# A change to a kernel

A Trainium2 kernel in raw Bass. Each change is traced through the code before it is run; then its result is given, and at the end why.

## The inputs

From the reference program:

~~~python
D_MODEL = 1024
BATCH = 1
SEQ = 256
DEPTH = 2
A_HEADS = 4
A_QK_DIM = 64
A_V_DIM = 2 * A_QK_DIM
A_QK_COLS = A_HEADS * 2 * A_QK_DIM
A_WIDTH = A_HEADS * A_V_DIM
ROPE_THETA = 500000.0
ROPE_DIM = A_QK_DIM // 4
Q_BLOCK = 128
NEG_INF = -1e30
C_WIDTH = 512
CONV_WIDTH = 3
R_HEADS = 4
R_QK_DIM = 64
R_V_DIM = 2 * R_QK_DIM
R_QK_COLS = R_HEADS * R_QK_DIM
R_WIDTH = R_HEADS * R_V_DIM
R_CHUNK = 128
RET_THETA = 10000.0
N_BRANCH = 3
BRANCH_WIDTH = 512
EPS = 1e-6
SPLIT_SIZES = (A_QK_COLS, A_QK_COLS, A_WIDTH, A_WIDTH,
               C_WIDTH, C_WIDTH, C_WIDTH, C_WIDTH,
               R_QK_COLS, R_QK_COLS, R_WIDTH, R_WIDTH,
               N_BRANCH * D_MODEL)
IN_COLS = sum(SPLIT_SIZES)
FOX_HEADS = 8
FOX_HEAD_DIM = 64
MLA_HEADS = 8
MLA_Q_RANK = 256
MLA_KV_RANK = 128
MLA_NOPE_DIM = 64
MLA_ROPE_DIM = 32
MLA_V_DIM = 64
ROPE_THETA_2 = 10000.0
DN_HEADS = 8
DN_HEAD_DIM = 64
DN_CONV_WIDTH = 4
DN_CHUNK = 64
D_FF = 2816
NORM_EPS = 1e-6
N_IN = sum(IN_WIDTHS)
def setup_inputs(seed=0):
    out = dict(first_inputs(seed))
    for name, value in second_inputs(seed + 1).items():
        if name != "x":
            out[name + "_2"] = value
    return out
def setup_inputs(seed=0):
    import zlib
    import numpy as np
    out = dict(_drawn_inputs(seed))
    spreads = {}
    factors = {'attn_lambda': 2.945,
     'attn_subln_g': 99.177,
     'final_norm_g': 124.15,
     'b_gate_2': 8.209,
     'mla_q_norm_2': 35.2,
     'ffn1_norm_2': 3.762,
     'fox_b_f_2': 41.784,
     'dn_o_norm_2': 24.822,
     'ffn2_norm_2': 3.876,
     'mix_norm_2': 3.025,
     'mla_kv_norm_2': 8.0,
     'dn_a_log_2': 2.771,
     'w_br_fox_2': 6.742}
    for name, (base, spread) in spreads.items():
        noise = np.random.default_rng([zlib.crc32(name.encode()), seed]).standard_normal(out[name].shape)
        drawn = base * np.exp(spread * noise) if base else spread * noise
        out[name] = jnp.asarray(drawn.astype(out[name].dtype))
    for name, factor in factors.items():
        out[name] = (out[name] * factor).astype(out[name].dtype)
    return out
~~~

## The kernel

This version passes the check below. Parts that the changes do not touch are left out, as marked.

~~~python
import math
from contextlib import ExitStack
import numpy as np
import concourse.bass as bass
from concourse import mybir
from concourse.alu_op_type import AluOpType as ALU
F32 = mybir.dt.float32
F32R = mybir.dt.float32r
I32 = mybir.dt.int32
ACT = mybir.ActivationFunctionType
X = mybir.AxisListType.X
P = 128
SEQ = 256
# ... lines 14 to 18 left out
NEG = -1e30
A_HEADS, A_QK, A_V, A_ROT = 4, 64, 128, 16
R_HEADS, R_QK, R_V = 4, 64, 128
# ... lines 22 to 24 left out
FOX_H, MLA_H, DN_H, HD = 8, 8, 8, 64
M_QR, M_KVR, M_ROPE, M_QK = 256, 128, 32, 96
IN2 = 7096
CHUNK = 64
# ... lines 29 to 156 left out
def mixed(engine, splits=()):
    chains = {**chains2(), "W": splits}
    left = {c: iter([s for s in steps if takes(engine, s)]) for c, steps in chains.items()}
    out = [next(left[c]) for c in MIX[engine]]
    assert all(next(rest, None) is None for rest in left.values()), engine
# ... lines 162 to 164 left out
def banks_of(blk, step):
# ... lines 166 to 175 left out
        return [4, 5, 6, 7] if step[2] == 0 else []
    if k == "wo":
        return [4, 5, 6, 7] if step[1] == 0 else []
    if blk == 1:
# ... lines 180 to 186 stand in the diff
def piece_of(blk, step):
    k = step[0]
    if k in ("d", "dh"):
        return ("in", step[1])
# ... lines 191 to 205 left out
class Plan:
    def __init__(self, blk, before, mixed_, after):
# ... lines 208 to 229 left out
        at = {s: i for i, s in enumerate(steps)}
# ... lines 231 to 247 left out
        def before_in(ring, p):
            same = [q for q in ring if ring[q] == ring[p]]
# ... lines 250 to 293 left out
    for n, L in enumerate(LAYERS):
# ... lines 295 to 311 left out
def shape_constants():
    f = np.float32
    i, j = np.arange(P)[:, None], np.arange(P)[None, :]
    cols, at = [], {}
    def add(name, a):
        a = np.asarray(a, np.float64).astype(f).reshape(P, -1)
        at[name] = (sum(c.shape[1] for c in cols), a.shape[1])
# ... lines 319 to 328 stand in the diff
    add("ones", np.ones((P, P)))
    log_g = np.log(1.0 - 2.0 ** (-5.0 - np.arange(R_HEADS)))
    add("inv_freq", np.tile((10000.0 ** (-np.arange(M_ROPE // 2) / (M_ROPE // 2))).astype(f), (P, 1)))
    add("minus_half", np.full((P, 16), -0.5))
    add("eps", np.full((P, 8), EPS))
    shared = sum(c.shape[1] for c in cols)
    add("ret_decay", np.stack([np.where(j >= i, np.exp(np.maximum(j - i, 0) * g), 0.0) for g in log_g], 1))
# ... lines 336 to 362 left out
def build(nc, a, out):
    stack = ExitStack()
    with stack:
# ... lines 366 to 371 left out
        def v(ap, **kw):
            names = list(kw)
            return ap.rearrange("p (%s) -> p %s" % (" ".join(names), " ".join(names)),
                                **{n: kw[n] for n in names[:-1]})
# ... lines 376 to 378 left out
        scratch = sb("scratch", SCRATCH)
        const_1 = scratch[:, SCRATCH - ONCE:SCRATCH]
        def cst(name):
            o, n = CONST_AT[name]
            return const[:, o:o + n] if o < SHARED else const_1[:, o - SHARED:o - SHARED + n]
        ident = cst("ident")
# ... lines 385 to 418 left out
            def take(self, **kw):
                n = math.prod(kw.values())
                assert self.at + n <= self.size, (self.at, n, self.size)
                view = self.memory[:, self.at:self.at + n]
                self.at += n
                return v(view, **kw) if len(kw) > 1 else view
        def par_(L, name, n, table):
# ... lines 426 to 434 left out
        after_conv = Room(scratch, r.at, conv_from)
# ... lines 436 to 443 left out
        attention_end = r.at
        d_tok = r.take(t=TT, s=3, n=512)
        d_kb = r.take(t=TT, n=512)
# ... lines 447 to 453 stand in the diff
        both = r.take(w=2, h=8, n=SEQ)
        mqkT = both
        fox = Room(scratch, r.at, r.at - 4096)
        mv = r.take(t=TT, n=512)
        fqT = fox.take(j=4, n=SEQ)
        fkT = fox.take(j=4, n=SEQ)
        fv = fox.take(t=TT, n=512)
# ... lines 461 to 471 stand in the diff
        d_u, d_o = d_kb, d_cross
        g = Room(gates_, 3 * KD * SEQ)
        mraw = g.take(t=TT, n=440)
# ... lines 475 to 495 left out
        gc_rows = small.take(t=TT, n=P)
# ... lines 497 to 548 left out
        def bank_pair(L, step, n):
            b = PLANS[L[0]].uses[step][0][0]
            return v(banks[b // 2][:, :], b=2, n=512)[:, :, 0:n]
# ... lines 552 to 563 left out
        def filled(L, step, j=0):
            b, n = PLANS[L[0]].uses[step][j]
            return filled_[b](L, n + 1)
        def drained(L, step, j=0):
            b, n = PLANS[L[0]].uses[step][j]
            return drained_[b](L, n + 1)
        def bank_of(L, step, j=0):
            return bank[PLANS[L[0]].uses[step][j][0]]
        def fills(L, step, j=0):
            return filled_[PLANS[L[0]].uses[step][j][0]].sem
        def drains(L, step, j=0):
            return drained_[PLANS[L[0]].uses[step][j][0]].sem
# ... lines 576 to 679 left out
        inv2_done = Signal("inv2_done", 0, 4)
# ... lines 681 to 728 left out
        def _(sp):
            sp.dma_start(const[:, :], a["consts"][:, 0:SHARED]).then_inc(setup_const.sem, 16)
            sp.dma_start(const_1, a["consts"][:, SHARED:SHARED + ONCE]).then_inc(setup_const.sem, 16)
            for i, (names, n) in enumerate(((ROWS1, NR1), (ROWS2, NR2))):
                at = 0
                for name, rows in names:
                    src = a[name]
                    if len(src.shape) == 3:
                        src = src.rearrange("l w c -> l (w c)")
# ... lines 738 to 741 left out
            def load(L, piece):
                blk, l = L
                for name, row, tiles, col, n, to, width in dmas_of(blk, piece):
                    src = a[name]
                    if name == "w_branch":
                        src = src.rearrange("l b r c -> l (b r) c")
                    src = of_layer(src, l)[row:row + tiles * P, col:col + n].rearrange("(k p) c -> p k c", p=P)
# ... lines 749 to 779 left out
        def _(pe):
            seen = set()
            def claim(L, step, j=0):
                b, n = PLANS[L[0]].uses[step][j]
                sem, value = drained_[b](L, n)
                if value:
                    pe.wait_ge(sem, value)
                return bank[b]
# ... lines 788 to 792 left out
            def stand_alone():
                pe.sem_inc(waits_met, 1)
# ... lines 795 to 812 left out
            def turn(out_, in_):
                n = in_.shape[0]
                return pe.transpose(out_, in_, ident[0:n, 0:n])
# ... lines 816 to 849 left out
            def branch(L, i, jp):
                step = ("br", i, jp)
                if L[0] == 0:
                    if i == 1:
                        src = cT
                        if jp == 0:
                            pe.wait_ge(*c_done(L, 2))
                    else:
                        src = aT if i == 0 else rT
                        if jp == 0:
                            pe.wait_ge(*drained(L, ("FT", "diff", TT - 1) if i == 0 else ("RFT", TT - 1)))
                else:
                    src = (fox_T, mla_T, dn_T)[i]
# ... lines 863 to 898 left out
            def scores(L, kind, u):
# ... lines 900 to 909 left out
                accs = [claim(L, ("S", kind, u), c) for c in range(2)]
# ... lines 911 to 915 left out
                for c in range(2):
                    acc = accs[c]
                    rows = slice(64 * c, 64 * c + 64)
# ... lines 919 to 981 left out
            def r_inner(L, t):
                pe.wait_ge(*drained(L, ("RT", t)))
                for par_h in range(2):
                    acc = claim(L, ("RI", t), par_h)
                    rows = slice(64 * par_h, 64 * par_h + 64)
# ... lines 987 to 989 left out
                    mm.then_inc(fills(L, ("RI", t), par_h), 1)
            def r_state_(L):
# ... lines 992 to 995 left out
                for h in range(R_HEADS):
                    rows = slice(64 * (h % 2), 64 * (h % 2) + 64)
                    mm = pe.matmul(acc[rows, (h // 2) * P:(h // 2 + 1) * P], kz[:, h * R_QK:(h + 1) * R_QK],
                                   rv[:, 0, h * P:(h + 1) * P], start=True, stop=True)
                mm.then_inc(fills(L, ("RK",)), 1)
            def r_values(L, t):
# ... lines 1002 to 1010 left out
                mm.then_inc(fills(L, ("RV", t)), 1)
            def r_cross_(L):
                pe.wait_ge(*drained(L, ("RK",)))
                for par_h in range(2):
                    acc = claim(L, ("RC",), par_h)
                    rows = slice(64 * par_h, 64 * par_h + 64)
# ... lines 1017 to 1019 left out
                    mm.then_inc(fills(L, ("RC",), par_h), 1)
# ... lines 1021 to 1023 left out
            def gate_up(L, f, j):
# ... lines 1025 to 1032 left out
                mm.then_inc(fills(L, ("gu", f, j)), 1)
# ... lines 1034 to 1051 left out
            def down_last(L, f, i):
# ... lines 1053 to 1055 left out
                down_quarter(L, f, DOWNS - 1, i, (0, 1)).then_inc(fills(L, ("dn", f, 0), i), 1)
            def fox_decays(L):
# ... lines 1058 to 1062 left out
                pe.matmul(acc[0:8, P:SEQ], log_f[:, 1], tri, start=False, stop=True)\
                  .then_inc(fills(L, ("FC",)), 1)
            def latents_turned(L, t):
# ... lines 1066 to 1069 left out
                mm.then_inc(fills(L, ("MC", t)), 1)
            def up(L, t, i):
# ... lines 1072 to 1084 left out
                mm.then_inc(fills(L, ("u", t, i)), 1)
            def mla_turned(L, t, w, half_):
                step = ("MT", t, w, half_)
                acc = claim(L, step)
                pe.wait_ge(*m_roped(L, t + 1))
                for i in range(4):
                    c = (4 * half_ + i) * M_QK
                    mm = turn(acc[0:M_QK, i * P:(i + 1) * P], mqk[:, w, t, c:c + M_QK])
                mm.then_inc(fills(L, step), 1)
            def heads(g):
# ... lines 1095 to 1100 stand in the diff
                pe.wait_ge(*conv2_done(L, 2 * s + 2))
                for i in range(4):
                    mm = turn(acc[:, i * P:(i + 1) * P], conv_y[:, s, i, t * P:(t + 1) * P])
                mm.then_inc(fills(L, step), 1)
            def d_decays(L):
                acc = claim(L, ("DG",))
                pe.wait_ge(*small_done(L, 1))
                same = cst("same_chunk")
                for t in range(TT):
                    g, o = dgate[:, t], 160 * t
                    pe.matmul(acc[:, o:o + 8], cst("tri_chunk"), g, start=True, stop=True)
                    pe.matmul(acc[:, o + 8:o + 16], same, g, start=True, stop=True)
                    for c in range(2):
                        pe.matmul(acc[:, o + 16 + 8 * c:o + 24 + 8 * c],
                                  same[:, 64 * c:64 * c + 1].to_broadcast([P, P]), g, start=True, stop=True)
                    mm = pe.matmul(acc[0:8, o + 32:o + 32 + P], g, cst("tri_chunk"), start=True, stop=True)
                mm.then_inc(fills(L, ("DG",)), 1)
            def d_rows(L, t, g):
# ... lines 1119 to 1126 stand in the diff
                acc = claim(L, step)
                pe.wait_ge(*kn_done(L, t + 1))
                for n, src in enumerate(((d_tok[:, t, 0], d_tok[:, t, 1]), (d_kb[:, t],))[part]):
                    for pl in range(2):
                        at_ = (2 * g + pl) * P
                        mm = turn(at(acc, 2 * n + pl), src[:, at_:at_ + P])
                mm.then_inc(fills(L, step), 1)
            def d_products(L, name, t, g):
                step, u = (name, t, g), 2 * t + g
# ... lines 1136 to 1194 stand in the diff
                if c == 0:
                    pe.wait_ge(*drained(L, ("W", t, 1)))
                if (t, c) == (0, 0):
                    pe.wait_ge(*state_zero(L, 1))
                rows = slice(64 * c, 64 * c + 64)
                stand_alone()
                for o, src in ((0, d_wT), (256, d_qT)):
                    for pr in range(4):
                        for par_ in range(2):
# ... lines 1204 to 1207 left out
                            if (o, pr) == (256, 3):
                                mm.then_inc(fills(L, ("X1", t, c), par_), 1)
            def d_x3(L, t, c):
                acc = claim(L, ("X3", t, c))
                pe.wait_ge(*kw_done(L, 2 * t + 2))
                rows = slice(64 * c, 64 * c + 64)
                stand_alone()
                for h in range(DN_H):
                    of = slice(64 * (h % 2), 64 * (h % 2) + 64)
                    mm = pe.matmul(at(acc, h // 2, HD)[of], at(d_tok[rows, t, 1], h, HD), at(d_tok[rows, t, 0], h, HD),
                                   start=True, stop=True)
                mm.then_inc(fills(L, ("X3", t, c)), 1)
            def d_in(L, t):
                acc = claim(L, ("IN", t))
                pe.wait_ge(*drained(L, ("X1", t, 1)))
# ... lines 1223 to 1230 stand in the diff
                four_turned(L, ("DFT", t), dz[:, t])
            parts = {
                "norm": norm, "d": d, "br": branch, "wo": wo, "wl": wo_last, "S": scores, "T": probabilities_turned,
                "V": values, "FT": result_turned, "AT": a_turned, "RT": r_turned, "RI": r_inner,
# ... lines 1235 to 1241 left out
            for b in range(8):
                pe.sem_inc(filled_[b].sem, PLANS[0].per_layer[b])
# ... lines 1244 to 1252 left out
        def _(act):
            def copy(o, i):
                return act.activation(o, i, ACT.Copy)
# ... lines 1256 to 1260 left out
            def norm(L, m, t, h):
                act.wait_ge(*drained(L, ("norm", m, t, h)))
                part = 4 * h, 4 * h + 4, t * P, (t + 1) * P
                copy(quarter_of(h_high, *part), quarter_of(hT, *part)).then_inc(x_high.sem, 1)
            def split_weights(L, piece):
# ... lines 1266 to 1274 left out
                copy(ring_high[:, to:to + SLOT], ring[:, at:at + SLOT]).then_inc(w_high.sem, 1)
            def split_hidden(L, f, j):
                act.wait_ge(*drained(L, ("gu", f, j)))
                copy(hid_high[:, j % HID], hid[:, j % HID]).then_inc(hid_hi_done.sem, 1)
            def split_merged(L, jp):
                act.wait_ge(*summed(L, jp + 1))
                copy(h_high[:, 2 * jp:2 * jp + 2, :], merged[:, 2 * jp:2 * jp + 2, :]).then_inc(m_high.sem, 1)
            def read(L, step, o, rows=slice(0, P), n=None, j=0):
                act.wait_ge(*filled(L, step, j))
                src = bank_of(L, step, j)[rows, 0:n if n else math.prod(o.shape[1:])]
                if len(o.shape) == 3:
                    src = v(src, a=o.shape[1], b=o.shape[2])
                copy(o, src).then_inc(drains(L, step, j), 1)
            def tanh_half(L, step, n_done, done, o):
                act.wait_ge(*filled(L, step))
                act.activation(o, bank_of(L, step)[:, :], ACT.Tanh, scale=0.5).then_inc(done.sem, 1)
# ... lines 1291 to 1294 left out
            def d1(L, o):
# ... lines 1296 to 1312 left out
                elif n >= 11:
                    i, j = (n - 11) // 2, ((n - 11) % 2) * 4 + 2 * part
                    act.wait_ge(*filled(L, step))
                    act.activation(gates[:, i, j:j + 2, :], v(bank_of(L, step)[:, :], a=2, b=SEQ), ACT.Tanh,
                                   scale=0.5).then_inc(drains(L, step), 1)
            def d2(L, o):
                step, n, part = ("d", o), o // 2, o % 2
                if n == 0:
                    act.wait_ge(*filled(L, step))
                    src = v(bank_of(L, step)[:, :], a=2, b=256)
                    copy(mraw[:, :, 256:440] if part else mraw[:, :, 0:256], src[:, :, 72 * part:256])\
                        .then_inc(drains(L, step), 1)
# ... lines 1325 to 1332 left out
                elif n < 7:
# ... lines 1334 to 1338 left out
                    copy(craw[:, i % 2], v(acc[:, :], a=2, b=SEQ)).then_inc(craw_done.sem, 1)
                    for jj in range(2):
                        col = 3 * 12 + 4 * s + 2 * part + jj
                        ins = act.activation(conv_y[:, s, 2 * part + jj], acc[:, jj * SEQ:(jj + 1) * SEQ],
                                             ACT.Copy, scale=par_(L, "dn_conv_w_2", 48, PAR2)[:, col:col + 1])
                    ins.then_inc(drains(L, step), 1)
# ... lines 1345 to 1348 left out
                else:
# ... lines 1350 to 1356 left out
                    for jj in range(2):
                        col = 8 * i + j + jj
                        ins = act.activation(gates[:, i, j + jj, :], bank_of(L, step)[:, jj * SEQ:(jj + 1) * SEQ],
                                             ACT.Tanh, scale=0.5,
                                             bias=par_(L, "b_gate_2", 24, PAR2)[:, col:col + 1])
                    ins.then_inc(drains(L, step), 1)
# ... lines 1363 to 1398 left out
            def small_values(L):
                act.wait_ge(*z_done(L, 1))
                act_chain(act, act.activation(z_log[:, :, :], z_abs[:, :, :], ACT.Exp, scale=-1.0))
                for t in range(TT):
                    ins = act.activation(beta_t[:, t], mraw[:, t, 424:432], ACT.Tanh, scale=0.5)
# ... lines 1404 to 1406 left out
            def latent_sums(L):
                for t in range(TT):
                    act.activation(m_junk[:, t, 0:M_QR], mraw[:, t, 8:8 + M_QR], ACT.Square, scale=M_QR ** -0.5,
                                   accum_out=m_ss[:, t, 0:1])
                    ins = act.activation(m_junk[:, t, M_QR:M_QR + M_KVR], mraw[:, t, 264:392], ACT.Square, scale=M_KVR ** -0.5,
                                         accum_out=m_ss[:, t, 1:2])
                ins.then_inc(m_ss_done.sem, 1)
            def up(L, t, i):
# ... lines 1415 to 1417 left out
                else:
                    act.wait_ge(*filled(L, step))
                    src = v(bank_of(L, step)[:, :], a=4, b=P)
                    hs = slice(4 * (i - 2), 4 * (i - 2) + 4)
                    copy(v(mqk[:, 1, t], h=8, n=M_QK)[:, hs, 0:HD], src[:, :, 0:HD])
                    copy(v(mv[:, t], h=8, n=HD)[:, hs, :], src[:, :, HD:P]).then_inc(drains(L, step), 1)
            def mla_turned(L, t, w, h_):
# ... lines 1425 to 1428 left out
                copy(mqkT[0:M_QK, w, 4 * h_:4 * h_ + 4, t * P:(t + 1) * P],
                     v(bank_of(L, step)[0:M_QK, :], a=4, b=P)).then_inc(drains(L, step), 1)
# ... lines 1431 to 1434 left out
            def d_rows(L, t, g):
                act.wait_ge(*arg_done(L, 2 * t + g + 1))
                act.activation(d_decay[:, :, :], d_decay[:, :, :], ACT.Exp).then_inc(decay_done.sem, 1)
            def d_turned(L, t, g, part):
                step, u = ("DX", t, g, part), 2 * t + g
                act.wait_ge(*filled(L, step))
                acc = bank_of(L, step)
                if part == 0:
                    copy(d_kT, acc[:, 256:512])
# ... lines 1444 to 1449 stand in the diff
                "RT": lambda L, t: read(L, ("RT", t), rqkT[:, :, t * P:(t + 1) * P]),
                "RK": lambda L: read(L, ("RK",), r_state[:, :]),
                "RFT": lambda L, t: read(L, ("RFT", t), rT[:, :, t * P:(t + 1) * P]),
            }
            parts2 = splits | {
                "sq": norm_sums, "norm": norm, "d": d2, "S": scores, "T": turned, "V": values, "FT": result, "gu": gate_up,
                "SM": small_values, "SMa": latent_sums, "ct": conv_tanh, "u": up, "MT": mla_turned,
                "DT": lambda L, t, s: read(L, ("DT", t, s), d_tok[:, t, s]),
                "DG": d_decays, "R1": d_rows,
# ... lines 1459 to 1465 stand in the diff
            for name, table, dst, n in (("attn_subln_g", par1, PAR1["subln"], A_V),
                                        ("fox_b_f_2", par2, PAR2["f_bias"], 8),
                                        ("dn_dt_bias_2", par2, PAR2["dt_bias"], 8),
                                        ("dn_a_log_2", par2, PAR2["neg_a"], 8),
                                        ("dn_o_norm_2", par2, PAR2["o_norm"], HD)):
# ... lines 1471 to 1488 left out
        def _(dve):
            def link(ins):
                dve_chain(dve, ins)
            def tt(o, i0, i1, op):
                return dve.tensor_tensor(o, i0, i1, op)
# ... lines 1494 to 1497 left out
            def again(t_, n):
                return t_.unsqueeze(1).to_broadcast([t_.shape[0], n, t_.shape[1]])
# ... lines 1500 to 1507 left out
            def norm(L, m, t, h):
# ... lines 1509 to 1513 left out
                tt(hT[:, 4 * h:4 * h + 4, t * P:(t + 1) * P], v(bank_of(L, step)[:, :], a=4, b=P),
                   over(gain, P), ALU.mult).then_inc(drains(L, step), 1)
# ... lines 1516 to 1538 left out
            def silu2(L, step, done, th_, o):
# ... lines 1540 to 1543 left out
                stt(o, th_, 1.0, y, ALU.add, ALU.mult).then_inc(drains(L, step), 1)
                dve.wait_ge(*drained(L, step))
            def d1(L, o):
                step, n, part = ("d", o), o // 2, o % 2
                if n == 5:
                    silu2(L, step, tanh_done(L, part + 1), th[:, part], columns(az, part))
                    for t in range(TT):
                        o_ = v(az[:, t, 256 * part:256 * part + 256], h=2, n=P)
                        ins = tt(o_, o_, again(par_(L, "subln", A_V, PAR1), 2), ALU.mult)
# ... lines 1553 to 1555 left out
                elif n == 8:
                    dve.wait_ge(*filled(L, step))
                    dve.wait_ge(*drained(L, ("d", 14 + part)))
                    tt(cu[:, 2 * part:2 * part + 2, :], cu[:, 2 * part:2 * part + 2, :],
                       v(bank_of(L, step)[:, :], a=2, b=SEQ), ALU.mult).then_inc(drains(L, step), 1)
# ... lines 1561 to 1563 left out
                    for j in tiles:
                        ins = dve.tensor_scalar(cy[:, j], cu[:, j], w[:, 8 + j:9 + j], None, ALU.mult)
                    link(ins)
                    for back, tap in ((1, 1), (2, 0)):
                        for j in tiles:
                            ins = stt(cy[:, j, back:SEQ], cu[:, j, 0:SEQ - back], w[:, 4 * tap + j:4 * tap + j + 1],
# ... lines 1570 to 1640 left out
            def normed(src, rstd, groups, n, factor, done):
                link(tt(v(src, a=groups, b=n), v(src, a=groups, b=n), over(rstd, n), ALU.mult))
                tt(factor[0], src, factor[1], ALU.mult).then_inc(done.sem, 1)
# ... lines 1644 to 1656 left out
            def r_inner(L, t):
                decay = v(cst("ret_decay"), hh=2, par=2, n=P)
                for p_ in range(2):
                    dve.wait_ge(*filled(L, ("RI", t), p_))
                    tt(v(inner[:, t, p_ * 256:(p_ + 1) * 256], a=2, b=P),
                       v(bank_of(L, ("RI", t), p_)[:, 0:256], a=2, b=P), decay[:, :, p_, :],
                       ALU.mult).then_inc(drains(L, ("RI", t), p_), 1)
            def r_cross_(L):
                xi = v(cst("xi"), hh=2, par=2)
                for p_ in range(2):
                    dve.wait_ge(*filled(L, ("RC",), p_))
                    tt(v(r_cross, hh=2, par=2, n=P)[:, :, p_, :], v(bank_of(L, ("RC",), p_)[:, 0:256], a=2, b=P),
                       over(xi[:, :, p_], P), ALU.mult).then_inc(drains(L, ("RC",), p_), 1)
            def r_values(L, t):
                dve.wait_ge(*filled(L, ("RV", t)))
                acc = bank_of(L, ("RV", t))[:, :]
                if t == 0:
                    dve.tensor_copy(r_o[:, 0], acc).then_inc(drains(L, ("RV", t)), 1)
                else:
                    for p_ in range(2):
                        dve.wait_ge(*drained(L, ("RC",), p_))
                    tt(r_o[:, 1], r_cross, acc, ALU.add).then_inc(drains(L, ("RV", t)), 1)
# ... lines 1679 to 1684 left out
            def gate_up(L, f, j):
# ... lines 1686 to 1691 left out
                tt(hid[:, j % HID], ffn_gate[:, j % 4], acc[:, SEQ:2 * SEQ], ALU.mult).then_inc(drains(L, step), 1)
            def small_values(L):
                for o in range(2):
                    dve.wait_ge(*drained(L, ("d", o)))
                for t in range(TT):
                    tt(z[:, t, 0:8], mraw[:, t, 0:8], par_(L, "f_bias", 8, PAR2), ALU.add)
                    ins = tt(z[:, t, 8:16], mraw[:, t, 432:440], par_(L, "dt_bias", 8, PAR2), ALU.add)
# ... lines 1699 to 1708 left out
            def fox_decays(L):
# ... lines 1710 to 1712 left out
                dve.tensor_scalar(neg_c[0:8], bank_of(L, ("FC",))[0:8, 0:SEQ], -1.0 / FOX_SCALE, None, ALU.mult)\
                   .then_inc(drains(L, ("FC",)), 1)
            def latents(L, t):
# ... lines 1716 to 1718 left out
                tt(cT3[:, :, t * P:(t + 1) * P], v(bank_of(L, step)[:, 0:384], a=3, b=P), over(gain, P),
                   ALU.mult).then_inc(drains(L, step), 1)
            def taps(L, i):
# ... lines 1722 to 1726 left out
                for back in (1, 2, 3):
                    for jj, j in enumerate(tiles):
                        col = (3 - back) * 12 + 4 * s + j
                        ins = stt(conv_y[:, s, j, back:SEQ], craw[:, i % 2, jj, 0:SEQ - back], w[:, col:col + 1],
# ... lines 1731 to 1733 left out
                ins.then_inc(taps_done.sem, 1)
# ... lines 1735 to 1740 left out
            def d2(L, o):
                n, part = o // 2, o % 2
                if n == 7:
                    dve.wait_ge(*tanh_done(L, part + 1))
                    zc = columns(dz, part)
                    stt(zc, zc, 1.0, v(bank_of(L, ("d", o))[:, :], a=2, b=256), ALU.add, ALU.mult)\
                        .then_inc(drains(L, ("d", o)), 1)
                    dve.wait_ge(*drained(L, ("d", o)))
                    for t in range(TT):
                        o_ = v(dz[:, t, 256 * part:256 * part + 256], h=4, n=HD)
# ... lines 1751 to 1757 stand in the diff
                    link(tt(d_o, d_tok[:, t, s], d_tok[:, t, s], ALU.mult))
                    link(dve.reduce_sum(d_ss[:, t, 8 * s:8 * s + 8], v(d_o, a=8, b=HD), X))
                dve.tensor_scalar(d_ss[:, t], d_ss[:, t], 4 * EPS, None, ALU.add).then_inc(l2_var.sem, 1)
            def d_decays(L):
# ... lines 1762 to 1769 left out
                dve.tensor_copy(gc_rows[0:8], acc[0:8, :, 32:32 + P]).then_inc(drains(L, step), 1)
                tt(gc[:, :, 8:16], gc[:, :, 16:24], gc[:, :, 0:8], ALU.subtract).then_inc(dlt_done.sem, 1)
            def d_rows(L, t, g):
                step = ("R1", t, g)
# ... lines 1774 to 1781 stand in the diff
                dve.wait_ge(*l2_rstd(L, t + 1))
                q_, k_ = v(d_tok[:, t, 0], a=8, b=HD), v(d_tok[:, t, 1], a=8, b=HD)
                link(tt(k_, k_, over(d_rs[:, t, 8:16], HD), ALU.mult))
                stt(q_, q_, HD ** -0.5, over(d_rs[:, t, 0:8], HD), ALU.mult, ALU.mult)
                tt(v(d_kb[:, t], a=8, b=HD), k_, over(beta[:, t], HD), ALU.mult).then_inc(kn_done.sem, 1)
            def d_products(L, name, t, g):
                step = (name, t, g)
                for par_ in range(2):
# ... lines 1790 to 1803 stand in the diff
                tt(d_invT, d_invT, grid(bank_of(L, step, 0)), ALU.add).then_inc(drains(L, step, 0), 1)
                tt(d_inv, d_inv, grid(bank_of(L, step, 1)), ALU.add).then_inc(drains(L, step, 1), 1)
            def d_zt(L, t, g):
                dve.wait_ge(*filled(L, ("ZT", t, g)))
                tt(d_invT, d_invT, grid(bank_of(L, ("ZT", t, g))), ALU.add).then_inc(drains(L, ("ZT", t, g)), 1)
            def by_parity(t_, rows):
                return t_[rows].rearrange("p (pr par d) -> p par pr d", par=2, d=HD)
            def d_x1(L, t, c):
# ... lines 1812 to 1815 left out
                rows = slice(64 * c, 64 * c + 64)
                for par_ in range(2):
                    dve.wait_ge(*filled(L, step, par_))
                dve.wait_ge(*drained(L, ("U", t, 1)))
# ... lines 1820 to 1825 left out
                ins = tt(by_parity(d_cross, rows), both_[:, :, 256:512].rearrange("p b (a d) -> p b a d", d=HD),
                         eg_.unsqueeze(3).to_broadcast([64, 2, 4, HD]), ALU.mult)
                ins.then_inc(drains(L, step, 0), 1)
                dve.wait_ge(*drained(L, step, 0))
                dve.sem_inc(drains(L, step, 1), 1)
            def d_x3(L, t, c):
                link(tt(v(d_S1, a=4, b=HD), v(d_S, a=4, b=HD), over(gl[:, t, c], HD), ALU.mult))
                dve.wait_ge(*filled(L, ("X3", t, c)))
                tt(d_S, d_S1, bank_of(L, ("X3", t, c))[:, 0:256], ALU.add).then_inc(drains(L, ("X3", t, c)), 1)
                dve.wait_ge(*drained(L, ("X3", t, c)))
            def d_in(L, t):
                dve.wait_ge(*filled(L, ("IN", t)))
                dve.wait_ge(*drained(L, ("X1", t, 1)))
                tt(d_o, d_cross, bank_of(L, ("IN", t))[:, :], ALU.add).then_inc(drains(L, ("IN", t)), 1)
# ... lines 1840 to 1866 left out
            def setup_link(ins):
                n_link[0] += 1
                ins.then_inc(setup_chain, 1)
# ... lines 1870 to 1883 left out
            for i, turn_ in enumerate((0.25, 0.0)):
# ... lines 1885 to 1893 left out
                ins = dve.tensor_scalar(t_, t_, 3.1415925, -3.1415925, ALU.min, ALU.max)
# ... lines 1895 to 1925 left out
        def _(pool):
            def link(ins):
                pool_chain(pool, ins)
            def tt(o, i0, i1, op):
                return pool.tensor_tensor(o, i0, i1, op)
            def root(var, o, n, done):
                return tt(o, var, neg_half[:, 0:n], ALU.pow).then_inc(done.sem, 1)
            def root_of_x(L, m, t):
# ... lines 1934 to 1937 left out
                else:
                    pool.wait_ge(*var_done(L, 2 * m + t + 1))
                    link(tt(x_rstd[:, one], x_var[:, one], neg_half[:, 0:1], ALU.pow))
                    tt(diag[:, t], ident, x_rstd[:, one].to_broadcast([P, P]), ALU.mult).then_inc(diag_done.sem, 1)
# ... lines 1942 to 1946 left out
            def rope_attention(L, t):
                n = A_ROT // 2
                src = v(aqk[:, t], g=16, d=A_QK)
# ... lines 1950 to 1956 left out
            def rope_retention(L, t):
                n = R_QK // 2
                src = v(rqk[:, t], w=2, h=4, d=R_QK)
# ... lines 1960 to 1969 left out
            def d1(L, o):
# ... lines 1971 to 1975 left out
                elif o == 5:
# ... lines 1977 to 1980 left out
                    tt(v(kz, h=4, d=R_QK), v(rqk[:, 0], w=2, h=4, d=R_QK)[:, 1],
                       cst("zeta").unsqueeze(2).to_broadcast([P, 4, R_QK]), ALU.mult).then_inc(roped.sem, 1)
# ... lines 1983 to 2032 left out
            def d_keys(L, t, g):
                def over(t_):
                    return t_.unsqueeze(2).to_broadcast([P, 4, HD])
                def half(t_):
                    return v(t_[:, 256 * g:256 * g + 256], a=4, b=HD)
# ... lines 2038 to 2044 stand in the diff
                v_ = half(d_tok[:, t, 2])
                tt(v_, v_, over(half_beta[:, t, hs]), ALU.mult)
                pool.wait_ge(*filled(L, ("DX", t, g, 0)))
                k_ = half(d_tok[:, t, 1])
                tt(k_, k_, over(eg[:, t, 8 + 4 * g:12 + 4 * g]), ALU.mult).then_inc(kw_done.sem, 1)
            def level(L, t, b, g):
                if b == 2:
# ... lines 2052 to 2058 stand in the diff
                root(d_ss2[:, 8 * t:8 * t + 8], d_rs2[:, 8 * t:8 * t + 8], 8, dn_rstd)
            parts1 = {"rs": root_of_x, "d": d1, "br": branch, "F": finish, "RF": r_finish}
            parts2 = {"rs": root_of_x, "br": branch, "SMa": small_values, "u": up, "DP": d_stats,
                      "KW": d_keys, "Y": level, "DF": d_finish}
# ... lines 2063 to 2083 left out
~~~

## The check

Each version is built for the chip and then run in the instruction-level simulator with its race detector on. The run must end, and the outputs must be finite and agree with the reference within bounds. A version can fail by a data race, a semaphore race, a deadlock, NaN or inf, wrong values, a read of memory that it has not written, or a refusal by the build. The simulator fills memory that was never written with NaN and refuses most reads of bytes that still belong to an earlier tile. The race detector takes semaphore waits and drains, with what follows from them, as order. Queue order serves between TensorE's matmuls and transposes, except in the row-tile case below; on another engine it does not order a compute instruction's write after an earlier compute instruction's read, whatever the distance. It also counts as data races, when nothing orders them, two engines on one PSUM bank and 32-partition quadrant, reads included; two matmuls from different row tiles of one tiling mode into one bank and quadrant; and two Pool instructions in which different Q7 cores both read or both write the same 16 partitions, the cores being counted from each operand's start partition. A wait on an engine's compute instruction covers its earlier compute instructions. Most reads of SBUF or PSUM bytes last written under another tensor's name are refused, padding included.

## Change 1, to the kernel above

~~~diff
--- before.py
+++ after.py
@@ -180,7 +180,7 @@
         return {"S": [2, 3], "T": [2], "V": [3], "FT": [2], "FC": [2], "MC": [3],
                 "MT": [2 + step[-1]] if k == "MT" else [], "DT": [6 + step[1]] if k == "DT" else [],
                 "DG": [7], "R1": [5], "DX": [4 + step[-1]] if k == "DX" else [], "QK": [4, 5], "K1": [4, 5], "L1": [4],
-                "Y": [5], "Z": [4, 5], "ZT": [4], "W": [5], "U": [4],
+                "Y": [5], "Z": [4, 5], "ZT": [4], "W": [4, 5], "U": [4],
                 "X1": [6, 7], "X3": [6], "IN": [7], "DFT": [6]}.get(k, [])
     return {"AT": [6, 7], "RT": [7], "RI": [4, 5], "RK": [6], "RV": [7], "RC": [4, 5], "S": [4, 5], "T": [6],
             "FT": [6], "RFT": [6], "V": [7]}.get(k, [])
@@ -319,10 +319,12 @@
         cols.append(a)
     add("ident", np.eye(P))
     add("causal", np.concatenate([np.zeros((P, P)), np.where(j > i, NEG, 0.0)], 1))
+    r, q = i % CHUNK, np.arange(CHUNK)[None, :]
     for b in (1, 2, 4, 8, 16, 32):
-        add(f"below{b}", -1.0 * ((i // (2 * b) == j // (2 * b)) & (j % (2 * b) >= b) & (i % (2 * b) < b)))
+        add(f"below{b}", -1.0 * ((r // (2 * b) == q // (2 * b)) & (q % (2 * b) >= b) & (r % (2 * b) < b)))
+    add("decay_mask", np.where(q >= r, 0.0, NEG))
+    add("ident_chunk", 1.0 * (q == r))
     same = i // CHUNK == j // CHUNK
-    add("decay_mask", np.where((j >= i) & same, 0.0, NEG))
     add("tri", 1.0 * (i <= j))
     add("tri_chunk", 1.0 * ((i <= j) & same))
     add("same_chunk", 1.0 * same)
@@ -447,7 +449,7 @@
         d_w = r.take(n=256)
         d_qT = r.take(u=3, n=256)
         d_wT = r.take(u=3, n=256)
-        d_QK = r.take(u=3, h=4, n=P)
+        d_QK = r.take(u=3, h=4, n=CHUNK)
         d_S = r.take(n=256)
         d_S1 = r.take(n=256)
         d_cross = r.take(n=512)
@@ -461,11 +463,11 @@
         neg_c = fox.take(n=SEQ)
         dn_T = v(scratch[:, r.at - 5120:r.at - 4096], j=4, n=SEQ)
         br_tmp2 = v(at_sc[:, :, :, :].rearrange("p u c n -> p (u c n)"), u=2, n=512)
-        d_decay = after_conv.take(h=4, n=P)
-        d_M = after_conv.take(h=4, n=P)
-        d_inv = after_conv.take(h=4, n=P)
-        d_invT = after_conv.take(h=4, n=P)
-        d_Y = after_conv.take(h=4, n=P)
+        d_decay = after_conv.take(h=4, n=CHUNK)
+        d_M = after_conv.take(h=4, n=CHUNK)
+        d_inv = after_conv.take(h=4, n=CHUNK)
+        d_invT = after_conv.take(h=4, n=CHUNK)
+        d_Y = after_conv.take(h=4, n=CHUNK)
         d_kT = after_conv.take(n=256)
         d_kbT = after_conv.take(n=256)
         d_C = d_decay
@@ -1095,6 +1097,7 @@
                 return [4 * g + 2 * pl + par_ for par_ in range(2) for pl in range(2)]
             def at(acc, n, width=P):
                 return acc[:, n * width:(n + 1) * width]
+            chunks = [slice(CHUNK * c, CHUNK * c + CHUNK) for c in range(2)]
             def d_tokens(L, t, s):
                 step = ("DT", t, s)
                 acc = claim(L, step)
@@ -1119,8 +1122,9 @@
                 acc = claim(L, ("R1", t, g))
                 pe.wait_ge(*drained(L, ("DG",)))
                 for n, h in enumerate(heads(g)):
-                    mm = pe.matmul(at(acc, n), ident[0:8, h:h + 1].to_broadcast([8, P]),
-                                   gc_rows[0:8, t, :], start=True, stop=True)
+                    for rows in chunks:
+                        mm = pe.matmul(at(acc, n, HD)[rows], ident[0:8, h:h + 1].to_broadcast([8, CHUNK]),
+                                       gc_rows[0:8, t, rows], start=True, stop=True)
                 mm.then_inc(fills(L, ("R1", t, g)), 1)
             def d_turned(L, t, g, part):
                 step = ("DX", t, g, part)
@@ -1136,59 +1140,57 @@
                 accs = [claim(L, step, par_) for par_ in range(2)]
                 src = d_qT[:, u % 3] if name == "QK" else d_kbT
                 for pl in range(2):
-                    for par_ in range(2):
-                        rows = slice(64 * par_, 64 * par_ + 64)
-                        mm = pe.matmul(at(accs[par_], pl), at(d_kT, pl)[rows], at(src, pl)[rows],
-                                       start=True, stop=True)
-                        if pl == 1:
-                            mm.then_inc(fills(L, step, par_), 1)
+                    for chunk in chunks:
+                        for par_ in range(2):
+                            rows = slice(64 * par_, 64 * par_ + 64)
+                            mm = pe.matmul(at(accs[par_], pl, HD)[chunk], at(d_kT, pl)[rows, chunk],
+                                           at(src, pl)[rows, chunk], start=True, stop=True)
+                            if pl == 1 and chunk is chunks[1]:
+                                mm.then_inc(fills(L, step, par_), 1)
+            def d_blocks(acc, left, right):
+                for n in range(4):
+                    for chunk in chunks:
+                        mm = pe.matmul(at(acc, n, HD)[chunk], left(n)[chunk], right(n)[chunk], start=True, stop=True)
+                return mm
             def d_first(L, t, g):
                 acc = claim(L, ("L1", t, g))
                 pe.wait_ge(*inv2_done(L, 2 * t + g + 1))
-                for n in range(4):
-                    mm = turn(at(acc, n), d_invT[:, n])
-                mm.then_inc(fills(L, ("L1", t, g)), 1)
+                d_blocks(acc, lambda n: d_invT[:, n], lambda n: cst("ident_chunk")).then_inc(fills(L, ("L1", t, g)), 1)
             def d_y(L, t, b, g):
                 acc = claim(L, ("Y", t, b, g))
                 i = (2, 4, 8, 16, 32).index(b)
                 pe.wait_ge(*level_done(L, 5 * (2 * t + g) + i + 1))
                 if b == 2:
                     pe.wait_ge(*drained(L, ("L1", t, g)))
-                for n in range(4):
-                    mm = pe.matmul(at(acc, n), d_C[:, n], d_inv[:, n], start=True, stop=True)
-                mm.then_inc(fills(L, ("Y", t, b, g)), 1)
+                d_blocks(acc, lambda n: d_C[:, n], lambda n: d_inv[:, n]).then_inc(fills(L, ("Y", t, b, g)), 1)
             def d_z(L, t, b, g):
                 step = ("Z", t, b, g)
                 pe.wait_ge(*drained(L, ("Y", t, b, g)))
                 acc = claim(L, step, 0)
-                for n in range(4):
-                    mm = pe.matmul(at(acc, n), d_Y[:, n], d_invT[:, n], start=True, stop=True)
-                mm.then_inc(fills(L, step, 0), 1)
+                d_blocks(acc, lambda n: d_Y[:, n], lambda n: d_invT[:, n]).then_inc(fills(L, step, 0), 1)
                 acc = claim(L, step, 1)
-                for n in range(4):
-                    mm = pe.matmul(at(acc, n), d_invT[:, n], d_Y[:, n], start=True, stop=True)
-                mm.then_inc(fills(L, step, 1), 1)
+                d_blocks(acc, lambda n: d_invT[:, n], lambda n: d_Y[:, n]).then_inc(fills(L, step, 1), 1)
             def d_zt(L, t, g):
                 acc = claim(L, ("ZT", t, g))
                 pe.wait_ge(*drained(L, ("Y", t, 32, g)))
-                for n in range(4):
-                    mm = pe.matmul(at(acc, n), d_Y[:, n], d_invT[:, n], start=True, stop=True)
-                mm.then_inc(fills(L, ("ZT", t, g)), 1)
+                d_blocks(acc, lambda n: d_Y[:, n], lambda n: d_invT[:, n]).then_inc(fills(L, ("ZT", t, g)), 1)
             def d_wt(L, t, g):
-                acc = claim(L, ("W", t, g))
-                pe.wait_ge(*drained(L, ("ZT", t, g)))
+                step = ("W", t, g)
+                accs = [claim(L, step, c) for c in range(2)]
                 pe.wait_ge(*kw_done(L, 2 * t + g + 1))
-                stand_alone()
                 for n, h in enumerate(heads(g)):
                     par_, pl = n // 2, n % 2
-                    mm = pe.matmul(at(acc, pl)[64 * par_:64 * par_ + 64], at(d_w, h - 4 * g, HD), d_invT[:, n],
-                                   start=True, stop=True)
-                mm.then_inc(fills(L, ("W", t, g)), 1)
+                    for c, chunk in enumerate(chunks):
+                        mm = pe.matmul(at(accs[c], pl, HD)[64 * par_:64 * par_ + 64], at(d_w, h - 4 * g, HD)[chunk],
+                                       d_invT[chunk, n], start=True, stop=True)
+                        if n == 3:
+                            mm.then_inc(fills(L, step, c), 1)
             def d_ut(L, t, g):
                 acc = claim(L, ("U", t, g))
                 for n, h in enumerate(heads(g)):
-                    mm = pe.matmul(at(acc, h - 4 * g, HD), d_invT[:, n], at(d_tok[:, t, 2], h, HD),
-                                   start=True, stop=True)
+                    for chunk in chunks:
+                        mm = pe.matmul(at(acc, h - 4 * g, HD)[chunk], d_invT[chunk, n],
+                                       at(d_tok[:, t, 2], h, HD)[chunk], start=True, stop=True)
                 mm.then_inc(fills(L, ("U", t, g)), 1)
             def d_x1(L, t, c):
                 accs = [claim(L, ("X1", t, c), par_) for par_ in range(2)]
@@ -1223,8 +1225,9 @@
                 pe.wait_ge(*drained(L, ("QK", t, 1)))
                 for g in range(2):
                     for n, h in enumerate(heads(g)):
-                        mm = pe.matmul(at(acc, h, HD), d_QK[:, (2 * t + g) % 3, n], at(d_tok[:, t, 0], h, HD),
-                                       start=True, stop=True)
+                        for chunk in chunks:
+                            mm = pe.matmul(at(acc, h, HD)[chunk], d_QK[chunk, (2 * t + g) % 3, n],
+                                           at(d_tok[:, t, 0], h, HD)[chunk], start=True, stop=True)
                 mm.then_inc(fills(L, ("IN", t)), 1)
             def d_result_turned(L, t):
                 pe.wait_ge(*dn_done(L, t + 1))
@@ -1444,6 +1447,14 @@
                     copy(d_qT[:, u % 3], acc[:, 0:256]).then_inc(drains(L, step), 1)
                 else:
                     copy(d_kbT, acc[:, 0:256]).then_inc(drains(L, step), 1)
+            def d_w_turned(L, t, g):
+                step = ("W", t, g)
+                for c in range(2):
+                    act.wait_ge(*filled(L, step, c))
+                copy(d_wT[:, (2 * t + g) % 3].rearrange("p (pl c n) -> p c pl n", pl=2, c=2),
+                     bank_pair(L, step, 128).rearrange("p c (pl n) -> p c pl n", pl=2)).then_inc(drains(L, step, 0), 1)
+                act.wait_ge(*drained(L, step, 0))
+                act.sem_inc(drains(L, step, 1), 1)
             splits = {"split": split_weights, "hs": split_hidden, "ms": split_merged}
             parts1 = splits | {
                 "sq": norm_sums, "norm": norm, "d": d1, "S": scores, "T": turned, "V": values, "FT": result, "AT": a_turned,
@@ -1459,7 +1470,7 @@
                 "DX": d_turned,
                 "L1": lambda L, t, g: read(L, ("L1", t, g), d_inv),
                 "Y": lambda L, t, b, g: read(L, ("Y", t, b, g), d_Y),
-                "W": lambda L, t, g: read(L, ("W", t, g), d_wT[:, (2 * t + g) % 3]),
+                "W": d_w_turned,
                 "U": lambda L, t, g: read(L, ("U", t, g), d_u[:, t, 256 * g:256 * g + 256]),
                 "DFT": lambda L, t: read(L, ("DFT", t), dn_T[:, :, t * P:(t + 1) * P]),
             }
@@ -1751,7 +1762,7 @@
                         ins = tt(o_, o_, again(par_(L, "o_norm", HD, PAR2), 4), ALU.mult)
                     link(ins)
             def grid(acc):
-                return v(acc[:, :], a=4, b=P)
+                return v(acc[:, 0:256], a=4, b=CHUNK)
             def d_stats(L, t):
                 for s in range(2):
                     dve.wait_ge(*drained(L, ("DT", t, s)))
@@ -1774,8 +1785,8 @@
                 dve.wait_ge(*filled(L, step))
                 gc_ = gc[:, t, 4 * g:4 * g + 4].rearrange("p (pl par) -> p par pl", par=2)
                 tt(d_decay.rearrange("p (par pl) n -> p par pl n", par=2),
-                   v(bank_of(L, step)[:, :], par=2, pl=2, n=P),
-                   gc_.unsqueeze(3).to_broadcast([P, 2, 2, P]), ALU.subtract).then_inc(drains(L, step), 1)
+                   v(bank_of(L, step)[:, 0:256], par=2, pl=2, n=CHUNK),
+                   gc_.unsqueeze(3).to_broadcast([P, 2, 2, CHUNK]), ALU.subtract).then_inc(drains(L, step), 1)
                 dve.wait_ge(*drained(L, step))
                 tt(d_decay, d_decay, again(cst("decay_mask"), 4), ALU.add).then_inc(arg_done.sem, 1)
             def d_scaled(L, t):
@@ -1790,14 +1801,14 @@
                     dve.wait_ge(*filled(L, step, par_))
                 dve.wait_ge(*decay_done(L, 2 * t + g + 1))
                 o = d_QK[:, (2 * t + g) % 3] if name == "QK" else d_M
-                ins = tt(o.rearrange("p (a b) n -> p a (b n)", a=2), bank_pair(L, step, 256),
+                ins = tt(o.rearrange("p (a b) n -> p a (b n)", a=2), bank_pair(L, step, 128),
                          d_decay.rearrange("p (a b) n -> p a (b n)", a=2), ALU.mult)
                 ins.then_inc(drains(L, step, 0), 1)
                 dve.wait_ge(*drained(L, step, 0))
                 dve.sem_inc(drains(L, step, 1), 1)
             def d_first(L, t, g):
                 link(tt(d_invT, d_M, again(cst("below1"), 4), ALU.mult))
-                tt(d_invT, d_invT, again(ident, 4), ALU.add).then_inc(inv2_done.sem, 1)
+                tt(d_invT, d_invT, again(cst("ident_chunk"), 4), ALU.add).then_inc(inv2_done.sem, 1)
             def d_z(L, t, b, g):
                 step = ("Z", t, b, g)
                 dve.wait_ge(*filled(L, step, 1))
@@ -2038,7 +2049,8 @@
                 pool.wait_ge(*kn_done(L, t + 1))
                 pool.wait_ge(*eg_done(L, 1))
                 if (t, g) != (0, 0):
-                    pool.wait_ge(*filled(L, ("W", t, 0) if g else ("W", t - 1, 1)))
+                    for c in range(2):
+                        pool.wait_ge(*filled(L, ("W", t, 0) if g else ("W", t - 1, 1), c))
                 hs = slice(4 * g, 4 * g + 4)
                 tt(v(d_w, a=4, b=HD), half(d_kb[:, t]), over(eg[:, t, hs]), ALU.mult)
                 pool.wait_ge(*drained(L, ("DT", t, 2)))
@@ -2052,7 +2064,7 @@
                     pool.wait_ge(*drained(L, ("K1", t, g)))
                 else:
                     pool.wait_ge(*filled(L, ("Y", t, b // 2, g)))
-                tt(d_C, d_M, cst(f"below{b}").unsqueeze(1).to_broadcast([P, 4, P]), ALU.mult)\
+                tt(d_C, d_M, cst(f"below{b}").unsqueeze(1).to_broadcast([P, 4, CHUNK]), ALU.mult)\
                     .then_inc(level_done.sem, 1)
             def d_finish(L, t):
                 pool.wait_ge(*dn_var(L, t + 1))
~~~

### Trace

1. The hunks in order.
- banks_of: W goes from bank [5] to [4, 5].
- Constants: the below masks, decay_mask and the new ident_chunk become 64 wide.
- Buffers: d_QK, d_decay, d_M, d_inv, d_invT and d_Y go from 4x128 to 4x64 columns, so d_kT and d_kbT move down.
- PE: `chunks` is added. R1, QK/K1, L1, Y, Z, ZT, W, U and IN become pairs of matmuls, one per 64-row chunk. L1 becomes a matmul with ident_chunk. W loses the ZT wait and `stand_alone()`.
- ACT: d_w_turned reads both banks and writes d_wT.
- DVE: grid, R1, products and first use 64 columns.
- Pool: d_keys waits on both W fills, and level uses [P, 4, 64].

2. Constants. `r` is [128,1] and `q` is [1,64], so each array is [128,64]. For b=32, the old mask needed i and j in one 64-block with j%64>=32 and i%64<32; the new one has the same value at (r, q). For b=1 the block is 2 wide, inside a chunk. decay_mask is 0 for q>=r, which is the old j>=i within a chunk. ident_chunk is added before "eps", hence inside `shared`, and cst takes it from `const`, which the setup DMA loads. The table shrinks: 7 arrays lose 64 columns, one of 64 is added.

3. Space and overlays. dn_T is `scratch[:, r.at - 5120:r.at - 4096]`, with `both` taking 4096. Does the smaller d_QK shift what dn_T covers? The 1024 columns before `both` are d_cross 512, d_S1 256 and d_S 256. These follow d_QK, so dn_T lies over the same three as before.

4. after_conv. d_kT was at offset 2560 and d_kbT at 2816; now they are at 1280 and 1536, over old d_inv and d_invT. ACT writes them earlier than those were written, at DX(0,0). Could a conv_y read still be pending there? conv_y has 3*4*256=3072 columns, and the old room also totalled 3072. If the two coincide, the old d_kT lay on s=2 and the new one lies on s=1. The DX fill already had to follow the s=2 transposes, and s=1 transposes come no later if the chain goes upward in s. Both conv_from and the chain are in omitted lines, so this remains a small uncertainty. At the end of life, K1 is the last reader of d_kT, before U reads d_invT.

5. R1. The operands are `ident[0:8, h:h+1]` broadcast to [8,64] and `gc_rows[0:8, t, rows]`. Chunk 1 writes partitions 64-127, columns 64n to 64n+63, with its own tokens. K=8 starts at partition 0 for both, so both use one row tile. DVE reads 0:256 as par, pl, 64; n=2*par+pl matches heads(g). For g=0 that is heads 0, 2, 1, 3, and gc_ is permuted the same way.

6. QK/K1. For pl=0 the order is chunk 0 with par 0 and 1, then chunk 1 with par 0 and 1. Row tile par_ writes only accs[par_], bank 4 or 5, so no bank receives two row tiles. The last matmul per bank is pl=1, chunk 1, which carries the increment. bank_pair gives [P,2,128], equal to the d_M view "p a (b n)" with 2x64.

7. d_blocks. Row tile 0 (partitions 0-63) writes output partitions 0-63, and row tile 1 writes 64-127. Do different row tiles share a bank and quadrant? They share a bank, but quadrants 0,1 and 2,3 are separate. The single increment sits on the last matmul; the Trainium skill's TensorE page states that matmuls complete in program order, so it covers chunk 0 as well. L1 gives invT.T @ I = inv, the former transpose. All operands are 64 rows by 64 columns starting at 0 or 64, which are allowed tile positions. Every matmul has start=True with disjoint outputs and nothing accumulates, so clearing bits loses no sum.

8. The inverse chain. L1 and Y reads take prod([4,64])=256 columns, all written. Z index 0 is Y.T@invT and index 1 is invT.T@Y, as before. DVE grid adds 256 columns. Pool masks d_M into d_C after K1 is drained, or after the previous Y fill, as before.

9. W writes. n=0,1 are par 0 and n=2,3 are par 1. Row tile c goes only to accs[c], output partitions 64*par_, columns 64*pl. At n=3 each bank increments. Had both chunks gone to one bank, row tiles would have met in one quadrant; the second bank removes that. The columns read, 0:128 over 128 partitions in both banks, are all written.

10. The removed ZT wait. d_wt reads d_invT, last changed by DVE's ZT add, which increments bank 4's drain. claim(W, 0) waits for bank 4's preceding use to drain. ZT uses only bank 4, so that use is ZT or one after it, and the cumulative count includes ZT's. Ordered. d_w is covered by kw_done(2t+g+1).

11. The removed `stand_alone()`. Its printed line is `pe.sem_inc(waits_met, 1)`, with no printed waiter. QK/K1 and r_inner issue 64-row matmuls after waits with no such call in their printed lines. No lost data order is visible.

12. d_w_turned. Destination (pl c n) viewed as c, pl, n; source c, (pl n). Token c*64+n of pair pl lands at pl*128+c*64+n, the old layout used by X1. The operand has three free dimensions, as DVE operands here already have. ACT waits on both fills. The copy increments drain 4; after its completion wait, sem_inc raises drain 5. X1 waits on drained("W", t, 1), index 0, which is the copy itself.

13. A new dependency: U on bank 4 now waits until ACT has drained W. Can that be a cycle? ACT's W needs only the two W fills, issued before U on PE. A cycle would need something before W in ACT's queue to wait, directly or through other engines, for something PE issues after U. MIX is omitted; the printed lines show no such item.

14. Semaphore order. Each later use of bank 4 or 5 is claimed after W's drain, so the next increment by DVE or ACT follows. Fills all come from PE. Counts derive from PLANS, so the extra use of bank 4 is included on all sides.

15. Overwrites. The next d_first rewrites d_invT after K1 is filled; K1 claims bank 4 after U is drained, so W and U have finished reading. Pool overwrites d_w after both W fills, since chunk 1's last reader increments bank 5. In U and IN, row tile c stays in output partitions of chunk c. d_QK[chunk, u%3, n] holds [j, i] within its chunk, and off-chunk products were masked to zero before, so values agree.

16. Forecast. The riskiest new access is W's matmuls from two row tiles, closed by `accs[c]` with banks [4, 5]; the dropped ZT wait is closed by the bank 4 claim. What remains is the unseen MIX order, any unseen use of `waits_met`, and the moved d_kT. No fault follows from the printed lines, so a pass is expected.

Verdict before the run: it passes the check (chance of passing: 77 in 100).

### Result

The version passed the check.

## Why change 1 passed

A near version failed with a data race:

~~~text
RaceCondition: Single-core race (core 0)
WRITE(scratch) without proper synchronization with prior op READ(scratch) which is PE instruction #6226, but this WRITE is only synchronized with PE instructions through #6225.
Prior Instruction I-7628 :  PE Matmult out=[dt.float32@banks2_set+66112:[[1024, 64], [1, 64]]] in=[dt.float32@scratch_set+1507392:[[23480, 64], [1, 64]], dt.float32@scratch_set+1516904:[[23480, 64], [1, 64]]] start_tensor_calc=True stop_tensor_calc=True tile_size=(64, 64) tile_position=(64, 64)  update:S[filled5]++1
[cut]
~~~

From that version to this one:

~~~diff
--- before.py
+++ after.py
@@ -2050,5 +2050,6 @@
                 pool.wait_ge(*eg_done(L, 1))
                 if (t, g) != (0, 0):
-                    pool.wait_ge(*filled(L, ("W", t, 0) if g else ("W", t - 1, 1)))
+                    for c in range(2):
+                        pool.wait_ge(*filled(L, ("W", t, 0) if g else ("W", t - 1, 1), c))
                 hs = slice(4 * g, 4 * g + 4)
                 tt(v(d_w, a=4, b=HD), half(d_kb[:, t]), over(eg[:, t, hs]), ALU.mult)
~~~

W used to be filled in one bank, so one wait covered every read of `d_w`. Now each head issues two matmuls, `for c, chunk in enumerate(chunks)`, into `accs[c]`. At `n == 3` the chunk 0 matmul increments bank 4's fill, then the chunk 1 matmul, still reading `d_w` rows 64 to 127, increments bank 5's. Pool refills the single `d_w` buffer for the next (t, g). Its loop `for c in range(2):` over `pool.wait_ge(*filled(L, ..., c))` therefore has to include index 1.

The near version waited only on index 0, bank 4. Its message shows exactly one matmul uncovered: PE #6226, `tile_position=(64, 64)`, `update:S[filled5]++1`, with synchronization only through #6225. That fits chunk 1 of the last head, with #6225 likely the matmul that fills bank 4. The message does not print the writer; it is likely Pool's `tt(v(d_w, a=4, b=HD), ...)`, since only that wait differs.

The deciding rule, from the check's description and the message, is that a write must be ordered after an earlier read, and that a wait on an engine's compute instruction covers its earlier compute instructions but not its later ones.

The bank split itself, `"W": [4, 5]`, keeps the two row tiles out of one bank and quadrant at the same time, as the PSUM page of the Trainium skill requires. One shared bank was not run.

On a chip. No chip run of this version is shown, and a pass in the simulator leaves that open.

The trace in hindsight. Step 15 decided it: Pool refills `d_w` after both W fills because "chunk 1's last reader increments bank 5". The final step ranked the bank split as riskiest instead; the near run shows the second wait is also essential.

Step 3 is false in saying dn_T covers "d_cross 512, d_S1 256 and d_S 256". `mv = r.take(t=TT, n=512)` adds 1024 columns (two tiles) after `both` (4096), so `r.at - 5120` is the start of `both`, and dn_T covers its first 1024 columns.

Steps 4, 11 and 13 rested on left-out lines: the conv placement, whether `waits_met` has a waiter, and the MIX order. The pass settles in the simulator that the moved `d_kT`, the dropped `stand_alone()` and W's second bank cause no failure there.

To carry over. When one group of matmuls is split over two banks with separate fill semaphores, check that every engine overwriting a shared operand has a wait that covers the last matmul that reads it: on the fill which that matmul carries, on a later matmul's, or on something that follows from one of these.
